# A change to a kernel

A Trainium2 kernel in raw Bass. Each change is traced through the code before it is run; then its result is given, and at the end why.

## The inputs

From the reference program:

~~~python
D_MODEL = 1024
BATCH = 1
SEQ = 512
DEPTH = 1
HEAD_DIM = 64
FOX_HEADS = 8
NSA_HEADS = 8
NSA_KV_GROUPS = 2
NSA_REP = NSA_HEADS // NSA_KV_GROUPS
CMP_BLOCK = 32
CMP_STRIDE = 16
CMP_HIDDEN = 256
SLC_BLOCK = 64
SLC_TOPK = 16
WINDOW = 512
Q_BLOCK = 128
REL_BUCKETS = 32
REL_MAX_DIST = 128
D_FF = 4 * D_MODEL
RMS_EPS = 1e-6
NEG_INF = -1e30
FORCED_SCORE = 1e4
SCALE = HEAD_DIM ** -0.5
FOX_W = FOX_HEADS * HEAD_DIM
NSA_W = NSA_HEADS * HEAD_DIM
KV_W = NSA_KV_GROUPS * HEAD_DIM
IN_SPLITS = (FOX_W, FOX_W, FOX_W, FOX_HEADS,
             NSA_W, KV_W, KV_W, KV_W, KV_W, KV_W, KV_W, 3 * NSA_HEADS,
             D_MODEL, D_MODEL)
IN_WIDTH = sum(IN_SPLITS)
N_META = 16
BLOCK = 128
PAD = BLOCK - N_META
WINDOW_2 = 128
A_HEADS = 8
A_KV_HEADS = 2
A_HEAD_DIM = 64
B_HEADS = 8
B_HEAD_DIM = 64
B_Q_RANK = 256
B_KV_RANK = 128
IDX_HEADS = 4
IDX_DIM = 64
TOPK_MAX = 256
N_BUCKETS = 32
MAX_DISTANCE = 128
TOTAL_HEADS = A_HEADS + B_HEADS
EPS = 1e-6
NEG = -1e30
def setup_inputs(seed=0):
    out = dict(first_inputs(seed))
    for name, value in second_inputs(seed + 1).items():
        if name != "x":
            out[name + "_2"] = value
    return out
def setup_inputs(seed=0):
    import zlib
    import numpy as np
    out = dict(_drawn_inputs(seed))
    spreads = {}
    factors = {'cmp_pe_k': 4.62,
     'b_gates_2': 8.0,
     'q_norm_g_2': 8.0,
     'kv_norm_g_2': 4.542,
     'idx_k_ln_g_2': 4.916,
     'idx_k_ln_b_2': 8.0,
     'sinks_2': 29.869,
     'rel_bias_2': 2.739,
     'ffn_norm_g_2': 3.489}
    for name, (base, spread) in spreads.items():
        noise = np.random.default_rng([zlib.crc32(name.encode()), seed]).standard_normal(out[name].shape)
        drawn = base * np.exp(spread * noise) if base else spread * noise
        out[name] = jnp.asarray(drawn.astype(out[name].dtype))
    for name, factor in factors.items():
        out[name] = (out[name] * factor).astype(out[name].dtype)
    return out
~~~

## The kernel

This version passes the check below. Parts that the changes do not touch are left out, as marked.

~~~python
from contextlib import ExitStack
import numpy as np
import concourse.bass as bass
from concourse import mybir
F = mybir.dt.float32
R = mybir.dt.float32r
BF = mybir.dt.bfloat16
ALU = mybir.AluOpType
ACT = mybir.ActivationFunctionType
AX = mybir.AxisListType
T = 512
NM = 16
TM = T + NM
D = 1024
H = 8
HD = 64
NC = 31
RAW = 4
SPL = 3
# ... lines 20 to 24 left out
NR_ = 672
# ... lines 26 to 59 left out
def C(fn, *args, **kw):
    return lambda: fn(*args, **kw)
def build(nc, d, out):
    tiles = tile_list()
    with ExitStack() as ctx:
        def sb(name, shape, dt=F):
            return ctx.enter_context(nc.sbuf_tensor(name, shape, dt))
        def sem(name):
            return ctx.enter_context(nc.semaphore(name))
        nds = [0]
        class Queue:
            def __init__(self, name, eng):
                self.eng, self.sem, self.n, self.q, self.seen = eng, sem(name), 0, [], {}
            def wait(self, *toks):
                for tok in toks:
                    if tok is None:
                        continue
                    if isinstance(tok, list):
                        self.wait(*tok)
                        continue
                    s, v = tok
                    if self.seen.get(id(s), 0) < v:
                        self.seen[id(s)] = v
                        self.q.append(lambda s=s, v=v: self.eng.wait_ge(s, v))
            def op(self, fn, *toks, inc=True):
                self.wait(*toks)
                if not inc:
                    self.q.append(fn)
                    return None
                self.n += 1
                self.q.append(lambda: fn().then_inc(self.sem, 1))
                return (self.sem, self.n)
            def dma(self, dst, src, ds, *toks):
                self.wait(*toks)
                if ds is None:
                    nds[0] += 1
                    ds = [sem(f"s_dma{nds[0]}"), 0]
                self.q.append(lambda: self.eng.dma_start(dst, src).then_inc(ds[0], 16))
                ds[1] += 16
                return (ds[0], ds[1])
        PE = Queue("s_pe", nc.tensor)
        DV = Queue("s_dv", nc.vector)
        AC = Queue("s_ac", nc.scalar)
        PL = Queue("s_pl", nc.gpsimd)
        SP = Queue("s_sp", nc.sync)
        pe, dv, ac, pl = nc.tensor, nc.vector, nc.scalar, nc.gpsimd
        def dsem(name):
            return [sem(name), 0]
        Ah, Al = sb("Ah", [128, 8, TM], R), sb("Al", [128, 8, TM], R)
        Bh, Bl = sb("Bh", [128, 8, T], R), sb("Bl", [128, 8, T], R)
        WH = [sb(f"WH{i}", [128, 1024], R) for i in range(SPL)]
        WL = [sb(f"WL{i}", [128, 1024], R) for i in range(SPL)]
        WR = [sb(f"WR{i}", [128, 1024]) for i in range(RAW)]
        XT = sb("XT", [128, 8 * TM])
        AR = sb("AR", [128, 20288])
        CTX = sb("CTX", [128, 2 * T])
# ... lines 116 to 122 stand in the diff
        def bank(i):
# ... lines 124 to 131 stand in the diff
        c_tok = SP.dma(CST[:, :], d["cst"], None)
        c2_tok = PL.dma(CS2[:, 0:416], d["cs1"], None)
        one_tok = DV.op(C(dv.memset, ONE[:, :], 1.0))
        idb_tok = DV.op(C(dv.memset, NS[:, :], 1.0))
        idb_tok = DV.op(C(dv.tensor_copy, IDB[:, :], ident), c_tok)
        x3 = XT[:, :].rearrange("p (k t) -> p k t", k=8)
        x_tok = [SP.dma(x3[:, 2 * k:2 * k + 2, 0:T], d["xT"][:, 2 * k:2 * k + 2, :], None) for k in range(4)]
# ... lines 139 to 142 left out
        st = {"dma": 0, "split": 0, "use": 0, "ns": 0}
        def load_tile():
            j = st["dma"]
            if j >= len(tiles):
                return
            st["dma"] += 1
            s, n = j % RAW, tiles[j][2]
            loaded[j] = SP.dma(WR[s][:, 0:n], d["w"][j, :, 0:n], raw_sem[s], raw_free[s])
        for _ in range(RAW):
            load_tile()
        def split_tile():
            j = st["split"]
            if j >= len(tiles):
                return
            st["split"] += 1
            name, _, n, split = tiles[j]
            s = j % RAW
            if not split:
                ready[j] = ([loaded[j]], WR[s], None)
                return
# ... lines 163 to 169 stand in the diff
            load_tile()
        idle_dv = []
        def run_idle(n):
            for _ in range(min(n, len(idle_dv))):
                idle_dv.pop(0)()
        def next_tile(name, ahead=True):
# ... lines 176 to 178 left out
            while st["split"] <= j + (SPL - 1 if tiles[j][3] and ahead else 0) and st["split"] < len(tiles):
                if st["split"] > j and not (tiles[st["split"]][3] and tiles[j][3]):
                    break
                split_tile()
            run_idle(8)
            PE.wait(ready[j][0])
# ... lines 185 to 191 left out
        def mm(o, l, r, start, stop, *toks, inc=False):
            return PE.op(C(pe.matmul, o, l, r, start=start, stop=stop), *toks, inc=inc)
        def feat(name, src, nk, o, *toks, kmap=None, ncol=T, cols=None, om=None, skip0=0):
            j, p = next_tile(name)
            PE.wait(*toks)
            w = cols or (lambda W, k: W[:, k * 128:(k + 1) * 128])
            sh, sl = src
            for k in range(nk):
                PE.wait(kmap[k] if kmap else None)
# ... lines 201 to 214 left out
        def feat2(names, src, o, waits, kmap):
            ts = [next_tile(names[0]), next_tile(names[1], ahead=False)]
            PE.wait(*waits)
            sh, sl = src
            last = [None, None]
            for k in range(8):
                PE.wait(kmap[k])
# ... lines 222 to 244 left out
        hA = (lambda k, a, b: Ah[:, k, a:b], lambda k, a, b: Al[:, k, a:b])
        hB = (lambda k, a, b: Bh[:, k, a:b], lambda k, a, b: Bl[:, k, a:b])
        def queued():
            return [(e.sem, e.n) for e in (PE, DV, AC, PL) if e.n]
        free = [None] * 8
        class Norm:
            def __init__(self, X, nk, width, n, gcol, put, tmp, b0, b1, dst=None, held=None):
                self.X, self.nk, self.width, self.n, self.gcol, self.put = X, nk, width, n, gcol, put
                self.tmp, self.b0, self.b1, self.dst = tmp, b0, b1, dst
                self.acc = [tmp[:, 0:TM], tmp[:, TM:2 * TM]]
                self.sq = [tmp[:, 2 * TM:3 * TM], tmp[:, 3 * TM:4 * TM]]
                self.hb = [tmp[:, 4 * TM:5 * TM], tmp[:, 5 * TM:6 * TM]]
                self.held = held if held is not None else {}
# ... lines 258 to 263 stand in the diff
                a = AC.op(C(ac.activation, dst, self.X(k), ACT.Square), *toks,
                          self.sqf[s] if k >= 2 else self.held.get("acc"))
                if k >= 2:
                    q, e = (PL, pl) if s == 0 else (DV, dv)
                    a = q.op(C(e.tensor_tensor, self.acc[s][:, W], self.acc[s][:, W], self.sq[s][:, W], ALU.add), a,
                             self.at[s])
                    self.sqf[s] = a
                self.at[s] = a
            def finish(self):
                self.sums()
                return self.scale()
# ... lines 275 to 286 stand in the diff
                pieces = [(slice(0, 128), slice(0, width // 128))]
                if width % 128:
                    pieces.append((slice(0, width % 128), slice(na - 1, na)))
                t = self.held.get("ns")
# ... lines 291 to 297 stand in the diff
                t2 = DV.op(C(dv.scalar_tensor_tensor, out=u, in0=u, scalar=-0.5, in1=v, op0=ALU.mult, op1=ALU.mult), t2)
                t2 = DV.op(C(dv.scalar_tensor_tensor, out=r, in0=u, scalar=1.5, in1=r, op0=ALU.add, op1=ALU.mult), t2)
                self.t2, self.r, self.na = t2, r, na
            def scale(self):
                width, b0, b1, t2, r, na = self.width, self.b0, self.b1, self.t2, self.r, self.na
                PE.wait(t2, free[b0], free[b1] if width > T else None, c_tok)
                for a in range(na):
                    n = min(128, width - 128 * a)
                    o = bank(b0)[:, 128 * a:128 * a + n] if a < 4 else bank(b1)[:, 0:n]
                    last = mm(o, r[0:n, a:a + 1].to_broadcast([n, 128]), ident[0:n, 0:n], True, True, inc=True)
                self.held["ns"] = last
                if width > T:
                    assert b1 == b0 + 1
                RB = PSF[:, b0 * 512:b0 * 512 + width]
                W = slice(0, width)
                hf = self.held.setdefault("hf", [None, None])
                for k in range(self.nk):
# ... lines 315 to 320 left out
                k = self.nk - 1
# ... lines 322 to 324 left out
                free[b0] = t
                if width > T:
                    free[b1] = t
                return [x for x in hf if x]
        def split_to(hi, lo, src, tok, *toks, pool=False):
            a = AC.op(C(ac.copy, hi, src), tok, *toks)
            if pool:
                return [a, PL.op(C(pl.tensor_tensor, lo, src, hi.bitcast(F), ALU.subtract), a)]
            b = DV.op(C(dv.tensor_tensor, lo, src, hi.bitcast(F), ALU.subtract), a)
            return [a, b]
# ... lines 335 to 341 stand in the diff
        held = {}
        def norm_to_A(width, gcol):
            return Norm(lambda k: x3[:, k, 0:width], 8, width, float(D), gcol, put_A(width), NT, 0, 1, held=held)
        def evac(o, i, scale, tok, *toks, eng=None):
            if eng is AC:
                return AC.op(C(ac.activation, o, i, ACT.Copy, scale=scale), tok, *toks)
            return DV.op(C(dv.tensor_scalar, o, i, scale, None, ALU.mult), tok, *toks)
# ... lines 349 to 354 stand in the diff
        XKV = [AR[:, 6144 + 1024 * i:7168 + 1024 * i].rearrange("p (g t) -> p g t", g=2) for i in range(2)]
        NQ = AR[:, 8192:10240].rearrange("p (a t) -> p a t", a=4)
        KS = AR[:, 10240:11264].rearrange("p (g t) -> p g t", g=2)
        KW = AR[:, 11264:12288].rearrange("p (g t) -> p g t", g=2)
        V2 = AR[:, 12288:13312].rearrange("p (a t) -> p a t", a=4)
        FG = AR[:, 13312:13440].rearrange("p (a t) -> p a t", a=4)
# ... lines 361 to 368 stand in the diff
        SM = AR[:, 19872:20288]
        nmx = [SM[:, 8 * i:8 * i + 8] for i in range(4)]
        rsm = [SM[:, 32 + 8 * i:40 + 8 * i] for i in range(4)]
        rcp = [SM[:, 64 + 8 * i:72 + 8 * i] for i in range(4)]
        GT = SM[:, 96:192].rearrange("p (a h b) -> p a h b", a=4, h=H)
        BFX = XT[:, 0:4096].rearrange("p (h t) -> p h t", h=H)
# ... lines 375 to 379 left out
        o_tok = [PL.dma(OHF, d["ohf"], None), PL.dma(OHR, d["ohr"], None), PL.dma(TB, d["tab"], None)]
        m_tok = PL.dma(MK, d["mk"], None)
        for c in range(2):
            last = mm(bank(4 + c)[0:24, 0:336], TB, OHR[:, 336 * c:336 * c + 336], True, True, o_tok, inc=True)
# ... lines 384 to 396 left out
        for a in range(8):
            src = bass.AP(tensor=d["scr2"].tensor, offset=7 - a, ap=[[62, 16], [1000, 4 * H], [1, NC]])
            bc_tok.append(PL.dma(BCF[16 * a:16 * a + 16, :, :], src, None, gc_tok))
        def toep(dst, c0, base, width, *toks):
            tk = []
            for a in range(8):
                src = bass.AP(tensor=d["scr"].tensor, offset=c0 * 16 * NR_ + base - 16 * a,
# ... lines 404 to 407 left out
        arena_tok = [done, last, gt, g_tok, gc_tok]
        AC.wait(done)
        DV.wait(done)
# ... lines 411 to 416 left out
        def tokmajor(name, widths, n, ks, mt=False, banks=(0, 1, 2, 3), mbank=None):
            k = 0
            for q, cnt in enumerate(ks):
                j, p = next_tile(name)
                PE.wait(*[free[b] for b in banks], free[mbank] if mt else None)
                for kk in range(cnt):
                    kx = k + kk
                    PE.wait(hk[kx])
                    s0, e = kx == 0, kx == 7
                    wa, wb = WH[p][:, kk * n:(kk + 1) * n], WL[p][:, kk * n:(kk + 1) * n]
                    for a in range(5 if mt else 4):
                        c0, c1 = 128 * a, min(128 * a + 128, TM)
                        o = bank(banks[a] if a < 4 else mbank)[0:c1 - c0, 0:n]
                        h1, l1 = Ah[:, kx, c0:c1], Al[:, kx, c0:c1]
                        mm(o, h1, wa, s0, False)
                        mm(o, l1, wa, False, False)
                        last = mm(o, h1, wb, False, e, inc=kk == cnt - 1)
# ... lines 434 to 437 left out
        for a in range(4):
            free[a] = fv_tok = evac(FV[:, a, :], bank(a), 1.0, t, eng=AC if a % 2 else DV)
        fv_toks = [free[2], free[3]]
        t = tokmajor("a2", None, 288, (3, 3, 2))
        for a in range(4):
# ... lines 443 to 454 stand in the diff
        t3 = AC.op(C(ac.activation, LT, LT, ACT.Ln, bias=1.0), t3)
# ... lines 456 to 463 stand in the diff
        for i in range(4):
            b = pb()
            t = feat("nq", hA, 8, bank(b), free[b])
            free[b] = nq_tok = evac(NQ[:, i, :], bank(b), 0.125, t, eng=AC)
        kv_tok = []
        for i in range(2):
            b = pb()
            t = feat("kv", hA, 8, bank(b), free[b])
            X = XKV[i]
            t1 = DV.op(C(dv.tensor_copy, X[0:64, 0, :], bank(b)[0:64, :]), t)
            free[b] = t2 = DV.op(C(dv.tensor_copy, X[64:128, 1, 0:T - 1], bank(b)[64:128, 1:T]), t)
            free[b] = t3 = DV.op(C(dv.tensor_copy, OT[64:128, 0:1], bank(b)[64:128, 0:1]), t,
                                 kv_tok[-1] if kv_tok else None)
            kv_tok.append([PL.dma(X[64:128, 0, 0:T - 1], X[0:64, 0, 1:T], None, t1),
                           PL.dma(X[0:64, 1, 1:T], X[64:128, 1, 0:T - 1], None, t2),
                           PL.dma(X[0:64, 1, 0:1], OT[64:128, 0:1], None, t3), t2])
# ... lines 480 to 504 left out
        for i, name in ((0, "w1k"), (1, "w1v")):
            PE.wait(free[2 + i], xp_tok[i])
# ... lines 507 to 517 left out
        for i in range(2):
            PE.wait(ht, free[4 + i])
            for c in range(2):
                last = PE.op(C(pe.transpose, bank(4 + i)[:, 64 * c:64 * c + 62], HP[i][:, 128 * c:128 * c + 128],
                               ident[0:62, 0:62]))
            free[4 + i] = ht_t = DV.op(C(
                dv.tensor_copy, hT[i].rearrange("p (c n) -> p c n", c=2)[:, :, 0:62],
                bank(4 + i)[:, 0:128].rearrange("p (c n) -> p c n", c=2)[:, :, 0:62]), last, cn_tok)
        for c in range(2):
            last = mm(bank(2)[:, 0:62], w2[:, 128 * c:128 * c + 128], hT[0][:, 64 * c:64 * c + 62],
                      c == 0, c == 1, ht_t, free[2], inc=True)
        free[2] = kc_tok = evac(kcT, bank(2)[:, 0:62], 0.5, last)
        for g in range(2):
            for c in range(2):
                last = mm(bank(3)[0:NC, 64 * g:64 * g + 64], hT[1][:, 64 * c + 31 * g:64 * c + 31 * g + 31],
                          w2[:, 256 + 64 * c:320 + 64 * c], c == 0, c == 1, free[3], inc=True)
# ... lines 534 to 563 stand in the diff
            line.clear()
        def group(qT, kTf, bias, blocks, Vf, extra, toks, vtoks, done):
            g = ai["g"]
            ai["g"] += 1
            gs, ob = g % 4, 6 + g % 2
            n = blocks[-1][0] + blocks[-1][1]
            wide = n > T
            nslot = len(blocks)
            for h in range(H):
                u = {}
# ... lines 574 to 599 stand in the diff
                    s = ai["pt"] % 2
                    ai["pt"] += 1
                    b = 4 if big else 4 + s
                    PE.wait([free[4], free[5]] if big else free[b], u["x"])
                    o0 = b * 512
# ... lines 605 to 611 stand in the diff
                    q, cp = (AC, ac.copy) if s else (DV, dv.tensor_copy)
                    if blocks[0][1] < 128:
                        first = 1
                        w = blocks[0][1]
                        tk.append(q.op(C(cp, pt[0:w, 0:128], PSF[0:w, o0:o0 + 128]), last, ptfree[s]))
                    c0, c1 = 128 * first, 128 * nslot
                    tk.append(q.op(C(cp, pt[:, c0:c1], PSF[:, o0 + c0:o0 + c1]), last, ptfree[s]))
# ... lines 619 to 622 left out
                def values(h=h, u=u):
                    PE.wait(u["tk"], vtoks, free[ob] if h == 0 else None)
                    o = bank(ob)[:, 64 * h:64 * h + 64]
                    for m, (c, w) in enumerate(blocks):
                        pv = mm(o, u["pt"][0:w, 128 * m:128 * m + 128], Vf(h, m), m == 0, m == nslot - 1,
# ... lines 628 to 634 left out
        def finish(pv, x, ob, gs, o, mult, toks, first=True, tmp=None):
# ... lines 636 to 647 left out
        def to_B(o, qt, k0, tok, b):
            for m in range(4):
                last = PE.op(C(pe.transpose, bank(b)[:, 128 * m:128 * m + 128], o[:, 128 * m:128 * m + 128],
                                                      ident), tok, free[b], inc=m == 3)
            hi = Bh[:, k0:k0 + 4, 128 * qt:128 * qt + 128]
            lo = Bl[:, k0:k0 + 4, 128 * qt:128 * qt + 128]
            src = bank(b).rearrange("p (a c) -> p a c", a=4)
            a = AC.op(C(ac.copy, hi, src), last)
            c = DV.op(C(dv.tensor_tensor, lo, src, hi.bitcast(F), ALU.subtract), a)
# ... lines 657 to 659 left out
        DV.wait(m_tok, bf_tok)
        NH_ = (lambda X: (lambda h: X[64 * (h % 2):64 * (h % 2) + 64, h // 2, :]))
        fqh, fkh, nqh = NH_(FQ), NH_(FK), NH_(NQ)
        obf = [vc_tok, vc_tok]
        for qt in range(4):
# ... lines 665 to 672 stand in the diff
                def turn_out():
                    obf[qt % 2], bt = to_B(O, qt, 0, t, qt % 2)
                    b_tok.append(bt)
                later.append([3, turn_out])
            group(lambda h, q0=q0: fqh(h)[:, q0:q0 + 128], lambda h, a, b: fkh(h)[:, a:b],
                  lambda h, q0=q0: MK[:, 384 - q0:512], [(128 * m, 128) for m in range(qt + 1)],
                  lambda h, m: FV[:, m, 64 * h:64 * h + 64], ext,
                  [fq_tok, fk_tok, cn_tok], fv_toks, done)
        OT2 = [FQ[:, 0, :], FQ[:, 1, :]]
        ON = [FQ[:, 2, :], FQ[:, 3, :], FK[:, 0, :], FK[:, 1, :]]
        PTC = [AR[:, 6144 + 1024 * i:7168 + 1024 * i] for i in range(2)]
        onf = [None] * 4
        ptc = [vc_tok, vc_tok]
        def compressed(qt):
            q0, u = 128 * qt, {}
            g = ai["g"]
# ... lines 689 to 695 stand in the diff
                    last = mm(bank(2 + h % 2)[:, 31 * (h // 2):31 * (h // 2) + 31], nqh(h)[:, q0:q0 + 128],
                              kcT[64 * (h % 2):64 * (h % 2) + 64, 31 * (h // 4):31 * (h // 4) + 31], True, True,
                              inc=h == H - 1)
                E = EB[e][:, 0:248].rearrange("p (h n) -> p h n", h=H)
                for w in range(2):
                    t = DV.op(C(dv.tensor_tensor, E[:, w:H:2, :],
                                bank(2 + w)[:, 0:124].rearrange("p (h n) -> p h n", h=4), BC[:, 3 - qt, w:H:2, :],
                                ALU.add), last, efree[e], bc_tok)
                    free[2 + w] = t
# ... lines 705 to 713 stand in the diff
                PE.wait(free[4], free[5], u["x"])
# ... lines 715 to 721 stand in the diff
                    tk.append(AC.op(C(ac.copy, pt[0:NC, 512 * s:512 * s + 512], bank(4 + s)[0:NC, :]), last, ptc[qt % 2]))
                    free[4 + s] = tk[-1]
                u.update(pt=pt, tk=tk)
            def values():
                PE.wait(u["tk"], vc_tok, free[ob])
                for h in range(H):
                    pv = mm(bank(ob)[:, 64 * h:64 * h + 64], u["pt"][0:NC, 128 * h:128 * h + 128],
                            vcm[:, h // 4, :], True, True, inc=h == H - 1)
                ptc[qt % 2] = pv
                vg = DV.op(C(dv.tensor_scalar, GT[:, qt, :, 0], GT[:, qt, :, 0], vals[:, qt:qt + 1], None, ALU.mult),
                           gate_tok)
                onf[qt] = finish(pv, u["xs"], ob, gs, ON[qt], GT[:, qt, :, 0], [vg, (PE.sem, PE.n)])
            push({"a": scores, "b": turn, "c": values})
        for qt in range(4):
            q0 = 128 * qt
            compressed(qt)
            for br, KX, v0 in ((1, KS, 0), (2, KW, 128)):
                def done(pv, x, ob, gs, qt=qt, br=br):
                    onf[qt] = t = finish(pv, x, ob, gs, ON[qt], GT[:, qt, :, br], [onf[qt], gate_tok], first=False,
                                         tmp=OT2[br - 1])
                    def turn_out():
                        _, bt = to_B(ON[qt], qt, 4, t, qt % 2)
# ... lines 744 to 746 left out
                group(lambda h, q0=q0: nqh(h)[:, q0:q0 + 128],
                      lambda h, a, b, KX=KX: KX[64 * (h % 2):64 * (h % 2) + 64, h // 4, a:b],
                      lambda h, q0=q0: BFX[:, h, 384 - q0:512], [(128 * m, 128) for m in range(qt + 1)],
# ... lines 750 to 752 left out
        def merge(names, brsrc, xtok, bt, nrm):
            M = AR[:, 0:4096].rearrange("p (k t) -> p k t", k=8)
            G = [AR[:, 4096 + 512 * i:4608 + 512 * i] for i in range(4)]
# ... lines 756 to 759 left out
            for i in range(8):
                tt = []
                for w, nm in ((0, ga), (1, gb)):
# ... lines 763 to 771 left out
                    t2 = PL.op(C(pl.tensor_scalar, G[sl], G[sl], 0.5, 0.5, ALU.mult, ALU.add), t1)
# ... lines 773 to 775 left out
                PE.wait(free[bb[0]], free[bb[1]], bt)
# ... lines 777 to 809 left out
        toks = queued()
# ... lines 811 to 814 left out
        RT = [AR[:, 4096 + 512 * i:4608 + 512 * i] for i in range(8)]
# ... lines 816 to 824 left out
        for q in range(4):
            km = {}
            for i, b, t in feats("f1", 8, hA, hk if q == 0 else None):
                sl = 2 * (i % 4)
                free[b] = t1 = AC.op(C(ac.activation, RT[sl], bank(b), ACT.Relu), t, rf[sl])
                t2 = DV.op(C(dv.tensor_tensor, RT[sl + 1], RT[sl], RT[sl], ALU.mult), t1, rf[sl + 1])
# ... lines 831 to 847 left out
        DV.wait(hend)
        AC.wait(hend)
# ... lines 850 to 853 left out
        KB = v3(4096, 4, TM)
        VB = v3(6208, 4, 512)
        VBm = AR[0:NM, 8256:8768]
        BA = v3(8768, 8, 256)
        AK = v3(10816, 2, TM)
        AV = v3(11872, 4, 128)
        AVm = AR[0:NM, 12384:12512]
        IQ = v3(12512, 2, 512)
        IK = AR[:, 13536:14064]
        SCo = [14064, 14208, 14480, 14880]
        SCw = [144, 272, 400, 528]
# ... lines 865 to 872 stand in the diff
        SM = AR[:, base + 3904:20288]
        nmx = [SM[:, 8 * i:8 * i + 8] for i in range(4)]
        rsm = [SM[:, 32 + 8 * i:40 + 8 * i] for i in range(4)]
        rcp = [SM[:, 64 + 8 * i:72 + 8 * i] for i in range(4)]
        IW = SM[:, 96:112].rearrange("p (a t) -> p a t", a=4)
        mx8 = [SM[:, 112 + 8 * i:120 + 8 * i] for i in range(4)]
        BBX = XT[:, :].rearrange("p (h t) -> p h t", h=H)
        ba_tok = toep(BA, 8, 399, 256, hend)
        bb_tok = toep(BBX, 16, 127, TM, hend, x2_tok)
        t = tokmajor("ik", None, 196, (5, 3), mt=True, mbank=4)
        LN = AR[:, base:base + 640].rearrange("p (a d) -> p a d", a=5)
# ... lines 884 to 886 left out
        def wide5(v):
            return v.rearrange("p (a u) -> p a u", u=1).to_broadcast([128, 5, 64])
        t0 = DV.op(C(dv.memset, LN[:, 4, :], 0.0), queued())
        t1 = DV.op(C(dv.tensor_copy, LN[:, 0:4, 64:128], PSA[:, 0:4, 128:192]), t)
        t1 = DV.op(C(dv.tensor_copy, LN[0:NM, 4, 64:128], PSA[0:NM, 4, 128:192]), t, t0)
# ... lines 892 to 896 left out
        t2 = DV.op(C(dv.tensor_reduce, mv, x_, AX.X, ALU.add), t1)
        t2 = DV.op(C(dv.tensor_scalar, mv, mv, -1.0 / 64, None, ALU.mult), t2)
        t2 = DV.op(C(dv.tensor_tensor, x_, x_, wide5(mv), ALU.add), t2)
# ... lines 900 to 904 left out
        t3 = DV.op(C(dv.tensor_tensor, r2_, r1_, r1_, ALU.mult), t3)
        t3 = DV.op(C(dv.scalar_tensor_tensor, out=r2_, in0=r2_, scalar=-0.5, in1=mq, op0=ALU.mult, op1=ALU.mult), t3)
        t3 = DV.op(C(dv.scalar_tensor_tensor, out=r1_, in0=r2_, scalar=1.5, in1=r1_, op0=ALU.add, op1=ALU.mult), t3)
        t4 = DV.op(C(dv.tensor_tensor, x_, x_, wide5(r1_), ALU.mult), t3)
        for c0, op in ((0, ALU.mult), (64, ALU.add)):
            t4 = DV.op(C(dv.tensor_tensor, x_, x_, CS2[:, c0:c0 + 64].rearrange("p (u d) -> p u d", u=1).to_broadcast(
                [128, 5, 64]), op), t4, c2_tok)
        ln_tok = DV.op(C(dv.tensor_copy, c_, x_), t4)
        for i in range(2):
            b = 5 + i
            t = feat("iq", hA, 8, bank(b), free[b])
            free[b] = iq_tok = evac(IQ[:, i, :], bank(b), 1.0, t, eng=AC)
        PE.wait(ln_tok, free[0], free[1])
        for a in range(5):
            np_ = 128 if a < 4 else NM
            last = PE.op(C(pe.transpose, PSF[:, 128 * a:128 * a + np_], LN[0:np_, a, :], ident[0:np_, 0:np_]))
        ik_tok = DV.op(C(dv.tensor_copy, IK[:, NM:TM], bank(0)), last)
# ... lines 922 to 928 stand in the diff
            w = SCw[qt]
            S = AR[:, SCo[qt]:SCo[qt] + w]
            tk = None
            for h in range(4):
# ... lines 933 to 935 left out
                PE.wait(free[b], free[b + 1], iq_tok, ik_tok)
                hb = 64 * (h % 2)
                for c0, c1 in ([(0, w)] if w <= T else [(0, T), (T, w)]):
                    last = mm(PSF[:, b * 512 + c0:b * 512 + c1], IQ[hb:hb + 64, h // 2, 128 * qt:128 * qt + 128],
                              IK[hb:hb + 64, c0:c1], True, True, inc=True)
                t1 = AC.op(C(ac.activation, rl[s][:, 0:w], PSF[:, b * 512:b * 512 + w], ACT.Relu),
                           last, rlf[s])
                free[b] = free[b + 1] = t1
                if h == 0:
                    tk = DV.op(C(dv.scalar_tensor_tensor, out=S[:, w - 144:w], in0=rl[s][:, w - 144:w],
# ... lines 946 to 963 left out
        for _ in range(16):
# ... lines 965 to 970 left out
        t1 = DV.op(C(dv.tensor_copy, ckr[:, 0:T], bank(b)), t)
        free[b] = t1
        t1 = DV.op(C(dv.tensor_copy, ckr[:, T:TM], bank(4)[:, 0:NM]), t)
        free[4] = t1
# ... lines 975 to 995 left out
        t1 = DV.op(C(dv.tensor_copy, AK[0:64, 0, NM:TM], bank(b)[0:64, :]), t)
        t2 = DV.op(C(dv.tensor_copy, AK[64:128, 1, NM:TM], bank(b)[64:128, :]), t)
        free[b] = t2
        t1 = DV.op(C(dv.tensor_copy, AK[0:64, 0, 0:NM], bank(4)[0:64, 0:NM]), t)
        t2 = DV.op(C(dv.tensor_copy, AK[64:128, 1, 0:NM], bank(4)[64:128, 0:NM]), t)
        free[4] = t2
# ... lines 1002 to 1012 left out
        j, p = next_tile("uq")
        for i in range(4):
            b = pb()
            PE.wait(free[b], bq2[0], bq2[1])
            for k in range(2):
                a, c = WH[p][:, 512 * k + 128 * i:512 * k + 128 * i + 128], WL[p][:, 512 * k + 128 * i:512 * k + 128 * i + 128]
                mm(bank(b), a, Bh[:, k, :], k == 0, False)
                mm(bank(b), a, Bl[:, k, :], False, False)
                last = mm(bank(b), c, Bh[:, k, :], False, k == 1, inc=k == 1)
            free[b] = qb_tok = evac(QB[:, i, :], bank(b), 0.125, last, eng=AC)
        tile_done(j, last)
        j, p = next_tile("ukv")
        ckh = Bh[:, 2:4, :].rearrange("p a t -> p (a t)")
        ckl = Bl[:, 2:4, :].rearrange("p a t -> p (a t)")
        PE.wait(ck2[0])
        for i in range(4):
            b = pb()
            a, c = WH[p][:, 128 * i:128 * i + 128], WL[p][:, 128 * i:128 * i + 128]
            for o, x0, x1, bb in ((bank(b), 0, T, b), (bank(4)[:, 0:NM], T, TM, 4)):
                PE.wait(free[bb])
# ... lines 1033 to 1040 stand in the diff
            c0 = 128 * a if a < 4 else T
            wa, wb = WH[p][:, 512:1024], WL[p][:, 512:1024]
            PE.wait(free[b])
# ... lines 1044 to 1055 stand in the diff
        aqh, qbh = NH_(AQ), NH_(QB)
        kbh = NH_(KB)
        b_tok = []
        DV.wait(ba_tok, bb_tok)
        for qt in range(4):
            q0 = 128 * qt
            kst = 0 if qt == 0 else q0 - 112
            if qt == 0:
                blocks = [(0, NM), (NM, 128)]
# ... lines 1065 to 1096 left out
        for qt in range(4):
            q0 = 128 * qt
            n = NM + 128 * (qt + 1)
            blocks = [(0, NM)] + [(NM + 128 * m, 128) for m in range(qt + 1)]
            def ext2(h, c0, c1, qt=qt):
                return [(IDB[:, :], SMK[:, so[qt] + c0:so[qt] + c1])]
            def done(pv, x, ob, gs, qt=qt):
                O = OB[qt % 2]
                t = finish(pv, x, ob, gs, O, None, obf[qt % 2])
# ... lines 1106 to 1109 left out
            group(lambda h, q0=q0: qbh(h)[:, q0:q0 + 128], lambda h, a, b: kbh(h)[:, a:b],
                  lambda h, q0=q0: BBX[:, h, 384 - q0:TM], blocks,
                  lambda h, m: VBm[:, 64 * h:64 * h + 64] if m == 0 else VB[:, m - 1, 64 * h:64 * h + 64],
                  ext2, [qb_tok, kb_tok, sm_tok, bb_tok, idb_tok], [vb_tok], done)
        flush()
        toks = queued()
        x_tok = PL.dma(x3[:, :, 0:T], d["x2"], None, toks, x2_tok)
        xt = merge(("ga2", "gb2", "br2", "wo2", CS2[:, 280:296]), hB, x_tok, b_tok, norm_to_A(T, gv[3]))
# ... lines 1118 to 1124 stand in the diff
            km = {}
            for i in range(n):
                b = 2 * (i % 2)
                if ci == 0 and i == 0:
                    tg, tu = feat2(("fg", "fu"), hA, [bank(b), bank(b + 1)], [free[b], free[b + 1]], hk)
# ... lines 1130 to 1133 left out
                t1 = AC.op(C(ac.activation, RT[sl], bank(b), ACT.Tanh, scale=0.5), tg, rf[sl])
                t2 = DV.op(C(dv.scalar_tensor_tensor,
                    out=RT[sl], in0=RT[sl], scalar=1.0, in1=bank(b), op0=ALU.add, op1=ALU.mult), t1, tg)
                free[b] = t2
                t3 = DV.op(C(dv.scalar_tensor_tensor,
                    out=RT[sl + 1], in0=RT[sl], scalar=0.5, in1=bank(b + 1), op0=ALU.mult, op1=ALU.mult),
                    t2, tu, rf[sl + 1])
# ... lines 1141 to 1153 left out
        PL.wait((outs[0][0], outs[0][1]), (outs[1][0], outs[1][1]))
        assert st["use"] == len(tiles)
# ... lines 1156 to 1162 left out
def columns(w, c0, n=128):
# ... lines 1164 to 1178 left out
def layout(a):
    w_in, w2 = a["w_in"][0], a["w_in_2"][0]
    tiles = tile_list()
# ... lines 1182 to 1189 left out
    for j, (name, i, n, _) in enumerate(tiles):
        if name in col:
            w, c0 = col[name]
# ... lines 1193 to 1214 left out
        elif name == "uq":
            t = rows(a["w_uq_2"][0], 0, 2)
        else:
            t = np.concatenate([a["w_uk_2"][0].reshape(128, 512), a["w_uv_2"][0].reshape(128, 512)], axis=1)
# ... lines 1219 to 1221 left out
    def fm(x):
        return np.ascontiguousarray(x.reshape(x.shape[0], 8, 128).transpose(2, 1, 0))
    cst = np.zeros((128, 196), np.float32)
    cst[:, 0:128] = np.eye(128)
# ... lines 1226 to 1233 stand in the diff
    cst[:, 194:195] = chunks(a["kv_norm_g_2"][0])
    cs1 = np.zeros((128, 416), np.float32)
    cs1[:, 0:16] = chunks(a["cmp_pe_k"][0].reshape(-1))
    cs1[:, 16:32] = chunks(a["cmp_pe_v"][0].reshape(-1))
# ... lines 1238 to 1242 left out
    cs2 = np.zeros((128, 296), np.float32)
    cs2[:, 0:64] = a["idx_k_ln_g_2"][0]
    cs2[:, 64:128] = a["idx_k_ln_b_2"][0]
    q, j = np.arange(128)[:, None], np.arange(144)[None, :]
    cs2[:, 128:272] = np.where(j > 16 + q, np.float32(NADM), np.float32(0.0))
# ... lines 1248 to 1257 left out
def kernel(**inputs):
# ... lines 1259 to 1263 left out
    d["scr"] = nc.dram_tensor("scr_tmp", (24, 16, NR_), F, kind="Internal").ap()
    d["scr2"] = nc.dram_tensor("scr2_tmp", (31968,), F, kind="Internal").ap()
# ... lines 1266 to 1271 left out
~~~

## The check

Each version is built for the chip and then run in the instruction-level simulator with its race detector on. The run must end, and the outputs must be finite and agree with the reference within bounds. A version can fail by a data race, a semaphore race, a deadlock, NaN or inf, wrong values, a read of memory that it has not written, or a refusal by the build. The simulator fills memory that was never written with NaN and refuses most reads of bytes that still belong to an earlier tile.

## Change 1, to the kernel above

~~~diff
--- before.py
+++ after.py
@@ -116,7 +116,7 @@
         CS2 = sb("CS2", [128, 416])
         CST = sb("CST", [128, 196])
         ONE = sb("ONE", [128, 1])
-        NS = sb("NS", [128, 24])
+        NS = sb("NS", [128, 25])
         IDB = sb("IDB", [128, 128], BF)
         PSA = ctx.enter_context(nc.psum_tensor("PSA", [128, 8, 512], F))
         PSF = PSA[:, :, :].rearrange("p b c -> p (b c)")
@@ -124,8 +124,8 @@
             return PSA[:, i, :]
         ident = CST[:, 0:128]
         gv = [CST[:, 128 + 8 * i:136 + 8 * i] for i in range(6)]
-        one_h = CST[0:8, 178:186]
-        bfor = CST[0:8, 186:187]
+        one_h = CST[0:40, 178:186]
+        bfor = CST[0:40, 186:187]
         vals = CST[:, 187:191]
         qn = CST[:, 192:194]
         kvn = CST[:, 194:195]
@@ -163,7 +163,8 @@
             p = st["ns"] % SPL
             st["ns"] += 1
             hi = AC.op(C(ac.copy, WH[p][:, 0:n], WR[s][:, 0:n]), loaded[j], split_free[p])
-            lo = DV.op(C(dv.tensor_tensor, WL[p][:, 0:n], WR[s][:, 0:n], WH[p][:, 0:n].bitcast(F), ALU.subtract),
+            q, e = (PL, pl) if name in ("bkv", "bq", "ak", "aq", "uq", "ukv") else (DV, dv)
+            lo = q.op(C(e.tensor_tensor, WL[p][:, 0:n], WR[s][:, 0:n], WH[p][:, 0:n].bitcast(F), ALU.subtract),
                        hi, loaded[j], split_free[p])
             raw_free[s] = [hi, lo]
             ready[j] = ([hi, lo], p, None)
@@ -258,6 +259,8 @@
                 self.sqf, self.at, self.xt = [None, None], [None, None], {}
             def stat(self, k, *toks):
                 W, s = slice(0, self.width), k % 2
+                if k == 7:
+                    AC.op(C(ac.activation, NS[:, 24:25], ONE[:, 0:1], ACT.Ln), one_tok)
                 self.xt[k] = list(toks)
                 dst = self.acc[k] if k < 2 else self.sq[s][:, W]
                 dst = dst[:, W] if k < 2 else dst
@@ -275,12 +278,14 @@
             def sums(self):
                 width, b0 = self.width, self.b0
                 na = (width + 127) // 128
-                PE.wait(self.at[0], self.at[1], free[b0], one_tok, idb_tok)
-                for a in range(na):
-                    c0, c1 = 128 * a, min(128 * a + 128, width)
-                    m = min(self.nk, 2)
-                    for i in range(m):
-                        last = mm(bank(b0)[0:c1 - c0, a:a + 1], self.acc[i][:, c0:c1], ONE[:, 0:1], i == 0, i == m - 1,
+                b1 = self.b1
+                PE.wait(free[b0], free[b1], one_tok, idb_tok)
+                m = min(self.nk, 2)
+                for i in range(m):
+                    PE.wait(self.at[i])
+                    for a in range(na):
+                        c0, c1 = 128 * a, min(128 * a + 128, width)
+                        last = mm(bank((b0, b1)[i])[0:c1 - c0, a:a + 1], self.acc[i][:, c0:c1], ONE[:, 0:1], True, True,
                                   inc=True)
                 self.held["acc"] = last
                 v, r, u = NS[:, 0:na], NS[:, 8:8 + na], NS[:, 16:16 + na]
@@ -291,7 +296,10 @@
                 for ps, cs in pieces:
                     t = DV.op(C(dv.tensor_scalar, v[ps, cs], bank(b0)[ps, cs], 1.0 / self.n, EPS, ALU.mult, ALU.add),
                               last, t)
-                free[b0] = t
+                    if m == 2:
+                        t = DV.op(C(dv.scalar_tensor_tensor, out=v[ps, cs], in0=bank(b1)[ps, cs], scalar=1.0 / self.n,
+                                    in1=v[ps, cs], op0=ALU.mult, op1=ALU.add), t)
+                free[b0] = free[b1] = t
                 t1 = AC.op(C(ac.activation, r, v, ACT.Ln), t)
                 t1 = AC.op(C(ac.activation, r, r, ACT.Exp, scale=-0.5), t1)
                 t2 = DV.op(C(dv.tensor_tensor, u, r, r, ALU.mult), t1)
@@ -335,7 +343,7 @@
         hk = {}
         def put_A(width):
             def put(k, src, t):
-                hk[k] = split_to(Ah[:, k, 0:width], Al[:, k, 0:width], src, t, pool=k % 2 == 0)
+                hk[k] = split_to(Ah[:, k, 0:width], Al[:, k, 0:width], src, t, pool=k % 2 == 1)
                 return hk[k]
             return put
         NT = AR[:, 8192:8192 + 6 * TM]
@@ -349,6 +357,8 @@
         nrm = norm_to_A(T, gv[0])
         for k in range(8):
             nrm.stat(k, x_tok[k // 2])
+        for _ in range(2):
+            split_tile()
         done = nrm.finish()
         FQ, FK = AR[:, 0:2048].rearrange("p (a t) -> p a t", a=4), AR[:, 2048:4096].rearrange("p (a t) -> p a t", a=4)
         FV = AR[:, 4096:6144].rearrange("p (a t) -> p a t", a=4)
@@ -361,8 +371,7 @@
         BC = AR[:, 13440:14432].rearrange("p (a h n) -> p a h n", a=4, h=H)
         BCF = AR[:, 13440:14432].rearrange("p (u n) -> p u n", u=4 * H)
         MK = AR[:, 14432:14944]
-        EB = [AR[:, 14944 + 528 * i:15472 + 528 * i] for i in range(2)]
-        PB = [AR[:, 16000 + 528 * i:16528 + 528 * i] for i in range(2)]
+        EB = [AR[:, 14944 + 528 * i:15472 + 528 * i] for i in range(4)]
         PTB = [AR[:, 17056 + 640 * i:17696 + 640 * i] for i in range(2)]
         OB = [AR[:, 18336 + 512 * i:18848 + 512 * i] for i in range(2)]
         OT = AR[:, 19360:19872]
@@ -443,12 +452,16 @@
             t1 = evac(V2[:, a, :], bank(a)[:, 0:256], 1.0, t)
             free[a] = fg_tok = DV.op(C(dv.tensor_copy, FG[:, a, :], bank(a)[:, 256:288]), t)
         v2_tok = fg_tok
-        LF = OB[0][0:8, :]
-        LT = OB[1][0:8, :]
+        LF = OB[0][0:40, :]
+        LT = OB[1][0:40, :]
+        FX = AR[:, 17056:17216].rearrange("p (a t) -> p a t", a=4)
+        t1 = DV.op(C(dv.memset, FX, 0.0), arena_tok)
+        for c0 in (0, 32):
+            t1 = DV.op(C(dv.tensor_copy, FX[:, :, c0:c0 + 8], FG[:, :, 0:8]), fg_tok, t1)
         for a in range(4):
-            last = PE.op(C(pe.transpose, bank(4)[0:8, 128 * a:128 * a + 128], FG[:, a, 0:8], ident),
-                         fg_tok, free[4], c_tok)
-        t1 = DV.op(C(dv.tensor_scalar, LF, bank(4)[0:8, :], bfor, None, ALU.add), last, arena_tok)
+            last = PE.op(C(pe.transpose, bank(4)[0:40, 128 * a:128 * a + 128], FX[:, a, :], ident),
+                         t1, free[4], c_tok)
+        t1 = DV.op(C(dv.tensor_scalar, LF, bank(4)[0:40, :], bfor, None, ALU.add), last, arena_tok)
         free[4] = t1
         t2 = DV.op(C(dv.scalar_tensor_tensor, out=LT, in0=LF, scalar=-1.0, in1=LF, op0=ALU.mult, op1=ALU.max), t1)
         t3 = AC.op(C(ac.activation, LT, LT, ACT.Exp, scale=-1.0), t2)
@@ -456,8 +469,14 @@
         t4 = DV.op(C(dv.scalar_tensor_tensor, out=LF, in0=LF, scalar=0.0, in1=LT, op0=ALU.min,
                                                    op1=ALU.subtract), t3)
         t4 = DV.op(C(dv.memset, LT, 1.0), t4)
-        ct_tok = DV.op(C(dv.tensor_tensor_scan, CTX[0:8, 0:T], LT, LF, 0.0, ALU.mult, ALU.add), t4)
-        cn_tok = DV.op(C(dv.tensor_scalar, CTX[0:8, T:2 * T], CTX[0:8, 0:T], -1.0, None, ALU.mult), ct_tok)
+        ct_tok = DV.op(C(dv.tensor_tensor_scan, CTX[0:40, 0:T], LT, LF, 0.0, ALU.mult, ALU.add), t4)
+        t1 = DV.op(C(dv.tensor_scalar, CTX[0:40, T:2 * T], CTX[0:40, 0:T], -1.0, None, ALU.mult), ct_tok)
+        CR = Bh[0:40, 4:6, :].rearrange("p a t -> p (a t)")
+        C1 = Bh[0:40, 6, 0:8]
+        t2 = AC.op(C(ac.copy, CR, CTX[0:40, :]), t1)
+        AC.op(C(ac.copy, C1, one_h), c_tok)
+        cn_tok = DV.op(C(dv.tensor_tensor, CR[32:40, :], CTX[32:40, :], CR[32:40, :].bitcast(F), ALU.subtract), t2,
+                       (AC.sem, AC.n))
         t1 = AC.op(C(ac.activation, GT, FG[:, :, 8:32].rearrange("p a (h b) -> p a h b", h=H), ACT.Tanh,
                                          scale=0.5), fg_tok)
         gate_tok = DV.op(C(dv.tensor_scalar, GT, GT, 0.5, 0.5, ALU.mult, ALU.add), t1)
@@ -534,30 +553,27 @@
         free[3] = vc_tok = evac(vcm, bank(3)[0:NC, 0:128].rearrange("p (g d) -> p g d", g=2), 0.5, last)
         w1_tok = vc_tok
         ai = {"s": 0, "g": 0, "pt": 0, "e": 0}
-        efree, pfree, ptfree = [None, None], [None, None], [None, None]
         obfree = [None, None]
         eb_tok = [arena_tok, arena_tok]
-        for x in range(2):
-            efree[x] = [arena_tok, cn_tok, vc_tok]
-            pfree[x] = [arena_tok, vc_tok]
-            ptfree[x] = [arena_tok]
+        efree = [[arena_tok, cn_tok, vc_tok] for _ in range(4)]
+        ptfree = [[arena_tok], [arena_tok]]
         line, later = [], []
         def push(unit):
             run_idle(2)
             line.append(unit)
             if unit:
                 unit["a"]()
-            if len(line) > 1 and line[-2]:
-                line[-2]["b"]()
             if len(line) > 2 and line[-3]:
-                line[-3]["c"]()
+                line[-3]["b"]()
+            if len(line) > 3 and line[-4]:
+                line[-4]["c"]()
             for it in list(later):
                 it[0] -= 1
                 if it[0] <= 0:
                     later.remove(it)
                     it[1]()
         def flush():
-            for _ in range(2):
+            for _ in range(3):
                 push(None)
             while later:
                 later.pop(0)[1]()
@@ -574,26 +590,25 @@
                 def scores(h=h, u=u):
                     s = ai["s"] % 2
                     ai["s"] += 1
-                    b = 2 if wide else 2 + s
+                    b = 2 * s if wide else 2 + s
                     S = PSF[:, b * 512:b * 512 + n]
-                    PE.wait([free[2], free[3]] if wide else free[b], toks)
+                    PE.wait([free[b], free[b + 1]] if wide else free[b], toks)
                     for c0, c1 in ([(0, T), (T, n)] if wide else [(0, n)]):
                         ex = extra(h, c0, c1) if extra else []
                         o = PSF[:, b * 512 + c0:b * 512 + c1]
                         last = mm(o, qT(h), kTf(h, c0, c1), True, not ex, inc=not ex)
                         for m, (l, r) in enumerate(ex):
                             last = mm(o, l, r, False, m == len(ex) - 1, inc=m == len(ex) - 1)
-                    e = ai["e"] % 2
+                    e = ai["e"] % 4
                     ai["e"] += 1
-                    E, P = EB[e][:, 0:n], PB[e][:, 0:n]
+                    E = P = EB[e][:, 0:n]
                     t = DV.op(C(dv.tensor_tensor_reduce, E, S, bias(h), -1.0, 3e38, ALU.add, ALU.min,
                                 nmx[gs][:, h:h + 1]), last, efree[e], gfree[gs])
                     free[b] = t
                     if wide:
-                        free[3] = t
+                        free[b + 1] = t
                     x = AC.op(C(ac.activation, P, E, ACT.Exp, bias=nmx[gs][:, h:h + 1], scale=-1.0,
-                                accum_out=rsm[gs][:, h:h + 1]), t, pfree[e])
-                    efree[e] = x
+                                accum_out=rsm[gs][:, h:h + 1]), t)
                     u.update(e=e, P=P, x=x)
                 def turn(h=h, u=u):
                     big = nslot > 4
@@ -605,7 +620,7 @@
                     for m, (c, w) in enumerate(blocks):
                         last = PE.op(C(pe.transpose, PSF[0:w, o0 + 128 * m:o0 + 128 * m + 128], u["P"][:, c:c + w],
                                        ident), inc=m == nslot - 1)
-                    pfree[u["e"]] = last
+                    efree[u["e"]] = last
                     pt = PTB[s]
                     tk = []
                     first = 0
@@ -665,8 +680,8 @@
             n = 128 * (qt + 1)
             q0 = 128 * qt
             def ext(h, c0, c1, q0=q0):
-                return [(CTX[0:8, q0:q0 + 128], one_h[:, h:h + 1].to_broadcast([8, c1 - c0])),
-                        (one_h[:, h:h + 1].to_broadcast([8, 128]), CTX[0:8, T + c0:T + c1])]
+                return [(CR[:, q0:q0 + 128], C1[:, h:h + 1].to_broadcast([40, c1 - c0])),
+                        (C1[:, h:h + 1].to_broadcast([40, 128]), CR[:, T + c0:T + c1])]
             def done(pv, x, ob, gs, qt=qt):
                 O = OB[qt % 2]
                 t = finish(pv, x, ob, gs, O, None, obf[qt % 2])
@@ -689,7 +704,7 @@
             ai["g"] += 1
             gs, ob = g % 4, 6 + g % 2
             def scores():
-                e = ai["e"] % 2
+                e = ai["e"] % 4
                 ai["e"] += 1
                 PE.wait(free[2], free[3], kc_tok, nq_tok)
                 for h in range(H):
@@ -705,9 +720,8 @@
                 t = DV.op(C(dv.tensor_reduce, nmx[gs], E, AX.X, ALU.max, negate=True), t, gfree[gs])
                 t = DV.op(C(dv.tensor_tensor, E, E,
                             nmx[gs][:, :].rearrange("p (h u) -> p h u", u=1).to_broadcast([128, H, NC]), ALU.add), t)
-                P = PB[e][:, 0:248]
-                x = AC.op(C(ac.activation, P, EB[e][:, 0:248], ACT.Exp), t, pfree[e])
-                efree[e] = x
+                P = EB[e][:, 0:248]
+                x = AC.op(C(ac.activation, P, P, ACT.Exp), t)
                 xs = DV.op(C(dv.tensor_reduce, rsm[gs], P.rearrange("p (h n) -> p h n", h=H), AX.X, ALU.add), x)
                 u.update(e=e, P=P, x=x, xs=xs)
             def turn():
@@ -715,7 +729,7 @@
                 for h in range(H):
                     last = PE.op(C(pe.transpose, PSF[0:NC, 2048 + 128 * h:2176 + 128 * h],
                                    u["P"][:, 31 * h:31 * h + 31], ident), inc=h == H - 1)
-                pfree[u["e"]] = [last, u["xs"]]
+                efree[u["e"]] = [last, u["xs"]]
                 pt = PTC[qt % 2]
                 tk = []
                 for s in range(2):
@@ -865,8 +879,7 @@
         SMK = AR[:, 14064 + 1344:14064 + 1344 + 672].bitcast(BF)
         so = [0, 144, 416, 816]
         base = 14064 + 1344 + 672
-        EB = [AR[:, base + 528 * i:base + 528 * i + 528] for i in range(2)]
-        PB = [AR[:, base + 1056 + 528 * i:base + 1056 + 528 * i + 528] for i in range(2)]
+        EB = [AR[:, base + 528 * i:base + 528 * i + 528] for i in range(4)]
         PTB = [AR[:, base + 2112 + 640 * i:base + 2112 + 640 * i + 640] for i in range(2)]
         OB = [AR[:, base + 3392:base + 3904], CTX[:, 0:512]]
         OT = CTX[:, 512:1024]
@@ -922,7 +935,7 @@
         ik_tok = DV.op(C(dv.tensor_copy, IK[:, 0:NM], bank(1)[:, 0:NM]), last)
         free[0] = free[1] = ik_tok
         sc_tok = [None] * 4
-        rl = [PB[0], PB[1]]
+        rl = [EB[2], EB[3]]
         rlf = [None, None]
         n_ = [0]
         for qt in (3, 2, 1, 0):
@@ -1033,8 +1046,8 @@
                 mm(o, a, ckh[:, x0:x1], True, False)
                 mm(o, a, ckl[:, x0:x1], False, False)
                 last = mm(o, c, ckh[:, x0:x1], False, True, inc=True)
-            free[b] = evac(KB[:, i, NM:TM], bank(b), 1.0, last)
-            free[4] = kb_tok = evac(KB[:, i, 0:NM], bank(4)[:, 0:NM], 1.0, last)
+            free[b] = evac(KB[:, i, NM:TM], bank(b), 1.0, last, eng=AC)
+            free[4] = kb_tok = evac(KB[:, i, 0:NM], bank(4)[:, 0:NM], 1.0, last, eng=AC)
         for a in range(5):
             b = pb()
             np_ = 128 if a < 4 else NM
@@ -1044,12 +1057,11 @@
             mm(bank(b)[0:np_, :], ckh[:, c0:c0 + np_], wa, True, False)
             mm(bank(b)[0:np_, :], ckl[:, c0:c0 + np_], wa, False, False)
             last = mm(bank(b)[0:np_, :], ckh[:, c0:c0 + np_], wb, False, True, inc=True)
-            free[b] = vb_tok = evac(VB[:, a, :] if a < 4 else VBm, bank(b)[0:np_, :], 1.0, last)
+            free[b] = vb_tok = evac(VB[:, a, :] if a < 4 else VBm, bank(b)[0:np_, :], 1.0, last, eng=AC)
         tile_done(j, last)
         ckb_tok = last
         al_tok = [(e.sem, e.n) for e in (PE, DV, AC)]
-        efree = [al_tok, al_tok]
-        pfree = [al_tok, al_tok]
+        efree = [al_tok] * 4
         ptfree = [al_tok, al_tok]
         gfree = [None] * 4
         obf = [al_tok, al_tok]
@@ -1118,7 +1130,7 @@
         rf = [None] * 8
         pe_b = None
         def put_out(k, src, t):
-            return (SP, PL)[k % 2].dma(out[k, :, :], src, outs[k % 2], t)
+            return SP.dma(out[k, :, :], src, outs[k % 2], t)
         outs = [dsem("s_out0"), dsem("s_out1")]
         nrm = Norm(lambda k: x3[:, k, 0:T], 8, T, float(D), gv[4], put_out, NT, 0, 1, held=held)
         for ci, n in enumerate(SIZES2):
@@ -1226,8 +1238,9 @@
     for i, g in enumerate((a["g_attn"][0], a["g_mlp"][0], a["attn_norm_g_2"][0], a["ffn_norm_g_2"][0],
                            a["final_norm_g_2"], a["g_final"])):
         cst[:, 128 + 8 * i:136 + 8 * i] = chunks(g)
-    cst[0:8, 178:186] = np.eye(8)
-    cst[0:8, 186] = a["b_forget"][0]
+    for r in (0, 32):
+        cst[r:r + 8, 178:186] = np.eye(8)
+        cst[r:r + 8, 186] = a["b_forget"][0]
     cst[:, 187:191] = 1.0
     cst[0:31, 187] = 0.0
     cst[:, 192:194] = chunks(a["q_norm_g_2"][0])
~~~

### Trace

1. The hunks, in diff order.
- `NS` grows to 25 columns. `one_h` and `bfor` grow to 40 rows of `CST`.
- `split_tile` puts `lo` on `PL` for six tile names.
- `stat` adds an `AC` Ln into `NS[:, 24:25]` at `k == 7`.
- `sums` puts the two partial sums in banks `b0` and `b1`, added by `DV`.
- `put_A` swaps the parity of `pool`. Two `split_tile()` calls come before the first `finish`.
- `EB` becomes four slots of 528 and `PB` goes.
- The forget-gate path gets `FX` (`AR[:, 17056:17216]`), 40 rows, `CR` and `C1` in `Bh`.
- `push` runs `b` at lag 2 and `c` at lag 3; `flush` pushes three times.
- `scores` uses banks `2 * s` when wide, and Exp runs in place.
- `ext` reads `CR` and `C1`; `compressed` gets the same slot changes.
- Layer two: `EB`, `rl`, `KB`/`VB` evacuation on `AC`, `efree`. `put_out` goes to `SP` only. `cst` gains a copy at row 32.

2. Does the Ln write to `NS[:, 24:25]` race with the `DV` memset of `NS`? `one_tok` is DV count 1 and the memset of `NS` is count 2, so the named wait does not cover it. In the first Norm, k=3 sets `self.sqf[1]` to a `DV` add. At k=5 `AC` waits for that add through `self.sqf[s]`. That count needs every earlier DV increment, the memset's among them. The Ln at k=7 stands later in the strict FIFO of ScalarE, as the Trainium skill's PSUM page states it. `v`, `r` and `u` end at column 21, so column 24 is shared with no reader. The order is sound, though not by the wait the line names.

3. `sums`. With nk=8, m=2: five columns (width 528) or four go to bank 0 from `acc[0]` and to bank 1 from `acc[1]`, each a lone start/stop matmul. A start clears bits and leaves data, so earlier columns survive. PE waits `free[b0], free[b1]` first. DV waits `last`, the highest PE count, then reads `bank(b0)`, then `bank(b1)` with `v` from SBUF, which is one PSUM input per instruction. `t` chains each piece to the next. For nk=1, `free[b1] = t` replaces an older token, but PE has already waited on that. The `b1` passed for the two small norms is in lines left out.

4. Splits. Tile 0 and tile 1 take slots 0 and 1 before `finish`; `next_tile` for j=0 then splits only tile 2 into slot 2. `PL` on `WL` and `WR` touches SBUF only, and its token is in `raw_free` and `ready`. Can PL lock up behind its DMAs? Every wait names a token already issued in program order, so no cycle can form. The `put_A` swap only moves which parity uses PL; both parities' sources already served a PL or a DV read, through the same helper.

5. Forget gates. `FX` is memset after `arena_tok`, and columns 0:8 and 32:40 get `FG`. The transposes wait `t1` and write `bank(4)[0:40]`. Rows 8:32 give log-sigmoid of 0, which is finite, and `one_h` is 0 there. All 40 rows of `LF`, `LT` and `CTX` are written before they are read. `CR` is 2*512 = 1024 columns, the width of `CTX`. `AC` rounds all rows; `DV` then replaces rows 32:40 by `CTX` minus the rounded value, in place element for element, after `t2` and `(AC.sem, AC.n)`, which covers the `C1` copy too. One-hot rows h and 32+h therefore add high and low parts: c_q from the first matmul and -c_k from the second. Contributions of the other rows are finite times zero.

6. Does another writer hit these bytes? `PTB[0]` overlays `FX`, with `ptfree` only `arena_tok`. Its copies also wait a later PE transpose, whose count includes the `FX` transposes. For `CR`, fox `to_B` writes `Bh[:, 0:4]`. NSA `to_B` writes `Bh[:, 4:8]`, but its AC copy waits on a transpose issued long after the last fox score, and matmuls complete in program order per the Trainium skill's TensorE page. Use of `Bh` in lines 480 to 504 is not printed.

7. Pipeline. Unit n: `a` at push n, `b` at n+2, `c` at n+3. `EB` slot n%4 is next written at push n+4, when `efree` already holds the transposes of push n+2. Those transposes wait `u["x"]`, so the in-place Exp is finished too. `PTB`: unit n+2 turns at push n+4, after `values` of n at n+3. `flush`: with last unit L, the second None gives `b` of L, the third `c` of L; the trailing slot is None and skipped. A stats set `gs` returns after four groups, at least 17 units, above the lag of 3. `obf` and `onf` are set in the same order as the `c` calls. `ON` in `FQ`/`FK` is written only after a PE token later than every fox score.

8. Wide banks. At n=528, s=0 uses banks 0 and 1, s=1 uses 2 and 3. `PE.wait([free[b], free[b + 1]])` precedes and both are set to `t` after. `to_B` waits `free[b]` for its bank; where it sets `free[b]` is in lines 657 to 659, left out. Is bank 0 crossed by anything else here? Turns use 4 and 5, values 6 and 7. A span of 528 floats from bank 0 or 2 ends inside the next bank.

9. Layer two. Four `EB` slots end at `base + 2112`, where `PTB` starts; in layer one 14944 + 2112 = 17056, likewise. `rl` as `EB[2]`, `EB[3]` has the addresses of the old `PB`, and `efree` is `al_tok`, as `pfree` was. KB and VB writes on AC wait PE matmuls that waited `ck2[0]`; `kb_tok` and `vb_tok` are AC counts, so one value covers all earlier evacuations. Some other tenants of that arena are not printed.

10. `put_out`: k and k+2 share a semaphore and the `hb` slot. The buffer's reuse goes through `hf`, so k+2 should be issued only after k has landed, as when two queues were used; the lines of that wait are left out. The final `PL.wait` names both semaphores.

11. Weighing. No fault follows from the printed lines. The riskiest new access is `CR` in `Bh`, closed by `cn_tok` in the fox `toks` on one side and by PE order ahead of NSA `to_B` on the other. What remains uncertain is the left-out `b1` arguments and any hidden tenant of `Bh`. The forecast is that the version passes.

Verdict before the run: it passes the check (chance of passing: 77 in 100).

### Result

The version failed with a data race.

~~~text
PsumBankConflict: PSUM bank conflict (core 0): PE WRITE(PSA) and the earlier PE WRITE(PSA) both use PSUM bank 3, partitions 0-31, and nothing orders them: the earlier instruction is PE instruction #642 and engine PE is only synchronized with PE instructions through #638. PSUM collision: two Tensor Engine matmuls from different row tiles (stationary operands at SBUF partitions 64 and 0, tiling mode 64x128) write the same PSUM bank quadrant (partitions 0-127 and 0-127) without ordering. The PE array runs different row tiles of one tiling mode concurrently; on trn2 this is NRT error 1004 (PSUM_COLLISION) at 4 or more fp32 columns per matmul and silently wrong sums at 1-2 columns.
Prior Instruction I-1516 :  PE Matmult wait:S[s_dv]>=123 out=[dt.float32@PSA_set+1536:[[4096, 128], [1, 128]]] in=[dt.float32@AR_set+1300480:[[20288, 64], [1, 128]], dt.float32@AR_set+1298432:[[20288, 64], [1, 128]]] start_tensor_calc=True stop_tensor_calc=False tile_size=(64, 128) tile_position=(64, 0) 
Current Instruction I-1517 :  PE Matmult out=[dt.float32@PSA_set+1536:[[4096, 128], [1, 128]]] in=[dt.float32r@Bh_set+3073:[[4096, 40], [0, 128]], dt.float32r@Bh_set+2048:[[4096, 40], [1, 128]]] start_tensor_calc=False stop_tensor_calc=False tile_size=(64, 128) tile_position=(0, 0) 
~~~

## Trying a fix

PSA+1536 is bank 3. I-1516 is head 1's score matmul of the first fox group: FQ at AR column 0 and FK at column 2048, partitions 64-127, row tile (64, 0). I-1517 is the first pair of ext: CR (Bh+2048) and column 1 of C1 (Bh+3073), 40 rows from partition 0, row tile (0, 0). The change from 8 rows to 40 set it off: eight rows fit a 32-row tile, while 40 take the 64-row mode of the scores, so two row tiles of one mode add into one bank. Queue order is not enough, and with ext present the first matmul has no increment. The repair needs that increment and a wait before the first extra matmul. Both ext pairs share row tile 0; no other printed place has this slip.

~~~diff
--- before.py
+++ after.py
@@ -597,7 +597,7 @@
                         ex = extra(h, c0, c1) if extra else []
                         o = PSF[:, b * 512 + c0:b * 512 + c1]
-                        last = mm(o, qT(h), kTf(h, c0, c1), True, not ex, inc=not ex)
+                        last = mm(o, qT(h), kTf(h, c0, c1), True, not ex, inc=True)
                         for m, (l, r) in enumerate(ex):
-                            last = mm(o, l, r, False, m == len(ex) - 1, inc=m == len(ex) - 1)
+                            last = mm(o, l, r, False, m == len(ex) - 1, last, inc=m == len(ex) - 1)
                     e = ai["e"] % 4
                     ai["e"] += 1
~~~

The first extra matmul now waits for the score matmul's own increment, so the two row tiles never overlap. For the second, last is None and is skipped; it shares row tile 0 with the first. The next score in that bank waits on free[b]. Counts on s_pe rise for builder and tokens alike, and the wait names an earlier instruction, so no deadlock arises. The remaining risk is a later fault that this early stop hid, such as another tenant of Bh. Chance of passing: 82 in 100.

The patched version passed the check.

The run confirms that the wait on the score matmul's increment removes the reported collision; the patched version was not run on a chip. The wait cures the odd heads but adds more order than needed: even fox heads already share row tile 0 with `ext`, and `ext2` brings `IDB` with 128 rows, another tiling mode. The 40 rows stay.

## Why change 1 failed

The PSUM page's rule decides: two TensorE writes from different row tiles of one tiling mode into one bank × quadrant need synchronisation. Before the change the `ext` operands had 8 rows at partition 0, which likely took a smaller tile and so another mode; no printout shows it. A chip would be harmed: the page measured error 1004 at four or more fp32 columns, and these matmuls write 128.

The trace in hindsight. Step 5 missed the fault, though its account of the values holds. It followed the values, "One-hot rows h and 32+h therefore add high and low parts", and took going from 8 to 40 contraction rows as a matter of arithmetic only. It did not ask which row tile 40 rows at partition 0 occupy, nor compare that with the 64-row score matmul of odd heads.

Step 6 leaned on "matmuls complete in program order", which the TensorE page does state. That use, for reads of `Bh` ahead of `to_B`, holds. But the same page runs row tiles concurrently, and the PSUM page asks for synchronisation between row tiles in one bank. Step 8 asked what else crosses bank 0 in the wide units and looked only at `to_B`, turns and values, not at the three matmuls inside one fox unit.

Printed code sufficed: `64 * (h % 2)` in `NH_`, `CR = Bh[0:40, 4:6, :]`, and the consecutive `mm` calls with no token between them, which the patched version supplies. Forty rows exceed 32, so they cannot fit a 32-row tile, as 8 rows can. Step 11's "No fault follows from the printed lines" is therefore false.

To carry over. When a change alters the row count or start partition of a matmul operand, work out the row tile of every matmul that writes the same PSUM bank and quadrant. Two writes there from different row tiles of one tiling mode need ordering beyond TensorE's program order, whether or not they belong to one accumulation group.
